# A change to a kernel

A Trainium2 kernel in Tile. Each change is traced through the code before it is run; then its result is given, and at the end why.

## The inputs

From the reference program:

~~~python
D_MODEL = 1024
BATCH = 1
SEQ = 2048
DEPTH = 2
GRID_W = 64
NA_HEADS = 8
NA_HEAD_DIM = 64
NA_WIN_ROWS = 8
NA_WIN_COLS = 16
NA_QBLOCK = 16
NA_KBLOCK = NA_QBLOCK + NA_WIN_COLS
WIDTH_A = NA_HEADS * NA_HEAD_DIM
GLA_HEADS = 4
GLA_DK = 64
GLA_DV = 128
GLA_RANK = 16
GLA_GATE_NORM = 16.0
WIDTH_B = GLA_HEADS * GLA_DV
HGRN_HEADS = 4
HGRN_DIM = 128
WIDTH_C = HGRN_HEADS * HGRN_DIM
SSD_HEADS = 8
SSD_HEAD_DIM = 64
SSD_GROUPS = 2
SSD_STATE = 128
SSD_CONV = 4
SSD_CHUNK = 64
WIDTH_D = SSD_HEADS * SSD_HEAD_DIM
SSD_CONV_CH = WIDTH_D + 2 * SSD_GROUPS * SSD_STATE
CONV_PAD = (SSD_CONV // 2, (SSD_CONV - 1) // 2)
REC_CHUNK = 16
N_EVEN = (DEPTH + 1) // 2
N_ODD = DEPTH // 2
EVEN_SPLITS = (WIDTH_A, WIDTH_A, WIDTH_A, WIDTH_A, GLA_HEADS * GLA_DK, GLA_HEADS * GLA_DK, WIDTH_B, WIDTH_B, GLA_RANK, GLA_RANK)
ODD_SPLITS = (WIDTH_C, WIDTH_C, WIDTH_C, WIDTH_C, WIDTH_C, WIDTH_D, SSD_CONV_CH, SSD_HEADS, SSD_HEADS)
DEEPNORM_ALPHA = (2 * DEPTH) ** 0.25
~~~

The reference program's inputs, by name, type and shape:

~~~text
x: float32 [1, 2048, 1024]
c: float32 [1, 1024]
ada_w: float32 [2, 1024, 3072]
ada_b: float32 [2, 3072]
ln_g: float32 [2, 1024]
ln_b: float32 [2, 1024]
e_w_in: float32 [1, 1024, 3616]
e_rpb: float32 [1, 8, 15, 31]
e_gla_w_up: float32 [1, 2, 16, 256]
e_gla_b: float32 [1, 2, 256]
e_gla_norm_g: float32 [1, 128]
e_w_out: float32 [1, 1024, 1024]
o_w_in: float32 [1, 1024, 4112]
hgrn_lb: float32 [2, 512]
o_hgrn_norm_g: float32 [1, 128]
o_conv_w: float32 [1, 4, 1024]
o_conv_b: float32 [1, 1024]
o_dt_bias: float32 [1, 2, 8]
o_a_log: float32 [1, 2, 8]
o_d_skip: float32 [1, 8]
o_ssm_norm_g: float32 [1, 512]
o_w_out: float32 [1, 1024, 1024]
~~~

## The kernel

This version passes the check below. Parts that the changes do not touch are left out, as marked.

~~~python
import math
from contextlib import ExitStack
import numpy as np
import concourse.bass as bass
import concourse.tile as tile
from concourse import mybir
from concourse._compat import with_exitstack
F32 = mybir.dt.float32
F32R = mybir.dt.float32r
I32 = mybir.dt.int32
AF = mybir.ActivationFunctionType
ALU = mybir.AluOpType
AX = mybir.AxisListType
PSUM = bass.MemoryType.PSUM
DRAM = bass.MemoryType.DRAM
P = 128
S = 2048
D = 1024
ND = D // P
NT = S // P
NG = S // 512
ALPHA = 4.0 ** 0.25
class Env:
    pass
# ... lines 25 to 73 left out
def gate_row(e, pool, tags, bank, gcol):
# ... lines 75 to 79 left out
    gate = pool.tile([P, D], F32, name="gate", tag=gtag, bufs=gbufs)
# ... lines 81 to 86 left out
class InProj:
    def __init__(self, e, x_dram, cols, w_flat, hp, wpools, sp, ps):
        self.e, self.x, self.cols, self.w = e, x_dram, cols, w_flat
        self.hp, self.wpools, self.sp, self.ps = hp, wpools, sp, ps
        self.hH, self.hL = [None, None], [None, None]
        self.turnw = 0
    def turned(self, half, g, d0, bank=None, xt=None):
        e, nc = self.e, self.e.nc
        r0 = half * HALF + g * 512
        if xt is None:
            xt = self.wpools[0].tile([P, 4, 2 * P], F32, name="xt", tag="wraw", bufs=e.raw_bufs)
        nc.sync.dma_start(xt, self.x[r0:r0 + 512, d0 * P:(d0 + 2) * P].rearrange("(t p) c -> p t c", p=P))
        pts = []
        for k in range(2):
            pt = bank("pt") if bank else self.ps.tile([P, 512], F32, name="pt", tag="o", bufs=e.o_bufs)
            for i in range(4):
                nc.tensor.transpose(pt[:, i * P:(i + 1) * P], xt[:, i, k * P:(k + 1) * P], e.ident)
            pts.append(pt)
        return pts
    def modulated(self, g, d, pt, act=False):
        e, nc, cols = self.e, self.e.nc, self.cols
        if d == 0:
            self.hH[g] = self.hp.tile([P, ND, 512], F32R, name="hH", tag=f"hH{g}")
            self.hL[g] = self.hp.tile([P, ND, 512], F32R, name="hL", tag=f"hL{g}")
        hH, hL = self.hH[g], self.hL[g]
        hf = self.sp.tile([P, 512], F32, name="hf", tag="st", bufs=e.st_bufs)
        if act:
            nc.scalar.activation(hf, pt, AF.Identity, bias=cols[:, d:d + 1], scale=cols[:, 8 + d:9 + d])
        else:
            nc.vector.tensor_scalar(hf, pt, cols[:, 8 + d:9 + d], cols[:, d:d + 1], ALU.mult, ALU.add)
        nc.scalar.copy(hH[:, d, :], hf)
        (nc.vector if d % 2 and not act else nc.gpsimd).tensor_sub(hL[:, d, :], hf, hH[:, d, :].bitcast(F32))
    def build(self, half, g, xtile=None, bank=None):
        for d0 in range(0, ND, 2):
            for k, pt in enumerate(self.turned(half, g, d0, bank=bank, xt=xtile and xtile(d0 // 2))):
                self.modulated(g, d0 + k, pt)
            yield
    def load(self, u):
        h, l, parts = self.loading(u)
        run(parts)
        return h, l
    def loading(self, u):
        e, nc, n = self.e, self.e.nc, u["n"]
        wp = self.wpools[self.turnw]
        self.turnw ^= 1
        h = wp.tile([P, ND * n], F32R, name="wh", tag="wh", bufs=1)
        l = wp.tile([P, ND * n], F32R, name="wl", tag="wl", bufs=1)
        def parts():
            src = self.w[u["w0"]:u["w0"] + P * ND * n].rearrange("(p x) -> p x", p=P)
            m = ND * n // 2
            for j in range(2):
                raw = self.wpools[0].tile([P, m], F32, name="wraw", tag="wraw", bufs=e.raw_bufs)
                sl = slice(j * m, (j + 1) * m)
                nc.sync.dma_start(raw, src[:, sl])
                nc.scalar.copy(h[:, sl], raw)
# ... lines 142 to 148 stand in the diff
        sl = slice(i * P, (i + 1) * P)
        for d in range(ND):
            if u["kind"] == "ch":
                ops = ((wh[:, d, sl], hH[:, d, :]), (wh[:, d, sl], hL[:, d, :]), (wl[:, d, sl], hH[:, d, :]))
                oo = o
            else:
                ops = ((hH[:, d, sl], wh[:, d, :]), (hH[:, d, sl], wl[:, d, :]), (hL[:, d, sl], wh[:, d, :]))
# ... lines 156 to 169 stand in the diff
            run(self.blocks(u, w, half, g))
    def start(self, u0, u1, tile, pbank, ada):
        e, nc = self.e, self.e.nc
        w = [[self.wpools[x].tile([P, ND, 256], F32R, name=nm, tag=nm, bufs=1) for nm in ("wh", "wl")] for x in range(2)]
        os = [[pbank("o" + u["name"]) for _ in range(2)] for u in (u0, u1)]
        more = self.build(0, 1, lambda n: tile([P, 4, 2 * P], "xt%d" % n))
        for p in range(ND // 2):
            ds = slice(2 * p, 2 * p + 2)
            pts = self.turned(0, 0, 2 * p, pbank, tile([P, 4, 2 * P], "xt"))
            with e.tc.high_priority(offset=100):
                ada(p)
            raw = tile([P, 2, 2, 256], "w0")
            for x, u in enumerate((u0, u1)):
                src = self.w[u["w0"]:u["w0"] + P * ND * 256].rearrange("(p d n) -> p d n", p=P, d=ND)
                nc.sync.dma_start(raw[:, x], src[:, ds])
                nc.scalar.copy(w[x][0][:, ds], raw[:, x])
                nc.gpsimd.tensor_sub(w[x][1][:, ds], raw[:, x], w[x][0][:, ds].bitcast(F32))
            for k, pt in enumerate(pts):
                self.modulated(0, 2 * p + k, pt, True)
            if p == ND // 2 - 1:
                next(more)
                next(more)
            for d in range(2 * p, 2 * p + 2):
                hH, hL = self.hH[0][:, d, :], self.hL[0][:, d, :]
                for x in range(2):
                    wh, wl = w[x]
                    for i in range(2):
                        sl = slice(i * P, (i + 1) * P)
                        for m, (a, b) in enumerate(((wh[:, d, sl], hH), (wh[:, d, sl], hL), (wl[:, d, sl], hH))):
                            nc.tensor.matmul(os[x][i], a, b, start=d == 0 and m == 0, stop=d == ND - 1 and m == 2)
        run(more)
        for x, u in enumerate((u0, u1)):
            for i in range(2):
                u["evac"](self, i, 0, os[x][i])
        yield
        for x, u in enumerate((u0, u1)):
            run(self.blocks(u, w[x], 0, 1))
        yield
    def turn(self, t0, t1, half, u0, u1, nxt, xtile, bank):
        w0, w1 = self.load(t0), self.load(t1)
        run(self.blocks(t0, w0, half, 0))
        run(self.blocks(t1, w1, half, 0))
        mix(self.build(nxt, 0, xtile, bank), self.blocks(t0, w0, half, 1))
        w0 = self.load(u0)
        run(self.blocks(t1, w1, half, 1))
        w1 = self.load(u1)
        mix(self.build(nxt, 1, xtile, bank), self.blocks(u0, w0, nxt, 0))
        run(self.blocks(u1, w1, nxt, 0))
        run(self.blocks(u0, w0, nxt, 1))
        run(self.blocks(u1, w1, nxt, 1))
# ... lines 220 to 225 stand in the diff
        for g in list(gs):
            if next(g, gs) is gs:
                gs.remove(g)
def ch_evac(e, dsts, funcs, scales, order=None):
    nc = e.nc
    def evac(ip, b, t0, o):
        st = ip.sp.tile([P, 512], F32, name="st", tag="st", bufs=e.st_bufs)
        so = st
        if order == "q":
            so = st.rearrange("p (n r c) -> p r n c", n=4, c=16)
            o = o.rearrange("p (r n c) -> p r n c", n=4, c=16)
        elif order == "k":
            so = st.rearrange("p (b c r) -> p b r c", b=2, r=4)
# ... lines 239 to 244 left out
        else:
            nc.scalar.activation(so, o, funcs[b], scale=scales[b])
        nc.sync.dma_start(dsts[b][:, t0:t0 + 512], st)
    return evac
def tok_evac(e, dst, n, func=AF.Copy, extra=None, tiles=False):
    nc, pair = e.nc, []
    def evac(ip, t0, o):
        k = t0 // P % 2
        if k == 0:
            pair[:] = [ip.sp.tile([P, 2, 256], F32, name="st", tag="st", bufs=e.st_bufs)]
        st = pair[0][:, k]
        if func == AF.Copy and k:
            nc.vector.tensor_copy(st, o[:, :256])
        elif func == AF.Silu and e.silu_by_sigmoid:
            nc.scalar.activation(st, o[:, :256], AF.Sigmoid)
            nc.vector.tensor_tensor(st, st, o[:, :256], ALU.mult)
        else:
            nc.scalar.activation(st, o[:, :256], func)
        if tiles:
            t1 = t0 - k * P
            nc.sync.dma_start(dst[t1:t1 + 2 * P, :].rearrange("(c r) n -> r c n", r=4)[2 * k:2 * k + 2], st)
        elif k:
            nc.sync.dma_start(dst[t0 - P:t0 + P, :].rearrange("(k p) c -> p k c", p=P), pair[0])
        if extra is not None:
            extra(ip, t0, o[:, 256:n])
    return evac
CH = 128
SC = 4
SW = SC * CH
NSEG = S // SW
def view(t, off, dims, p0=0, p1=P):
    a = t[p0:p1]
    return bass.AP(tensor=a.tensor, offset=a.offset + off, ap=[list(a.ap[0])] + [list(d) for d in dims])
class Rec:
    def __init__(self, e, pool, ps, heads, gcol, diag_scale, cd, name):
        self.e, self.pool, self.ps, self.heads, self.gcol = e, pool, ps, heads, gcol
        self.diag_scale, self.name, self.cd, self.od = diag_scale, name, cd, 1 - cd
        dr = e.dram
        self.opart = [[dr.tile([P, SW], F32, name=f"op{name}_{h}_{s}") for s in range(NSEG)] for h in range(len(heads))]
        self.qu = [dr.tile([P, 2, SW], F32, name=f"qu{name}_{s}") for s in range(NSEG)]
        self.deco = e.const.tile([P, NSEG * SC], F32, name=f"decb{name}")
        self.ca = None
        self.cb = None
    def bank(self, name):
        return self.ps.tile([P, 512], F32, name=name, tag="rg", bufs=self.e.rg_bufs)
    def blocks(self, lhs, rhs):
        nc = self.e.nc
        self.e.turn ^= 1
        pts = [self.ps.tile([P, SC, 32], F32, name="fine", tag=f"rf{hi}{self.e.turn}", bufs=1)
               for hi in range(len(self.heads))]
        for c in range(SC):
            for hi, (p0, k, *_r) in enumerate(self.heads):
                for b in range(4):
                    col = c * CH + b * 32
                    nc.tensor.matmul(pts[hi][b * 32:(b + 1) * 32, c, :], lhs(p0, k, col, b), rhs(p0, k, col, b),
                                     start=True, stop=True, tile_position=(p0, b * 32))
        return pts
    def pass_a(self, sg, prepared, v_load, par):
        e, nc, pool, heads = self.e, self.e.nc, self.pool, self.heads
# ... lines 304 to 306 left out
        T = pool.tile([P, 2 * SW], F32, name="T", tag=f"T{par}", bufs=1)
        S32 = pool.tile([P, nh, SC, 32], F32, name="S32", tag=f"S32{par}", bufs=1)
        Sf = pool.tile([P, nh, SC, CH], F32, name="Sf", tag=f"Sf{par}", bufs=1)
        pt = self.blocks(lambda p0, k, col, b: q[p0:p0 + k, col:col + 32],
                         lambda p0, k, col, b: kd[p0:p0 + k, col:col + 32])
        for hi in range(nh):
            nc.scalar.activation(S32[:, hi], pt[hi], AF.Copy, scale=self.diag_scale)
        tcur, toff, nb, tnext = F, 0, SW, 0
        for lev in range(7):
# ... lines 316 to 344 left out
            else:
                pts = [self.bank("l64")[:, :SC * 64].rearrange("p (c i) -> p c i", c=SC) for _ in heads]
# ... lines 347 to 368 left out
            tcur, toff, nb = T, tnext, n2
# ... lines 370 to 373 left out
        KT = pool.tile([P, 2, SC, CH], F32, name="KT", tag="KT", bufs=e.kt_bufs)
# ... lines 375 to 396 left out
        before = self.scan(pool, "stw", e.stw_bufs, "ca", cd, lambda c: T[:, toff + (1 - cd) * SC + c:][:, :1],
                           lambda c: pus[cd][:, c, :])
# ... lines 399 to 408 left out
        for hi, po in enumerate(pos):
            oo = pool.tile([P, SW], F32, name="oo", tag="uo", bufs=e.oo_bufs)
            nc.scalar.copy(oo, po.rearrange("p c v -> p (c v)"))
            nc.sync.dma_start(self.opart[hi][sg], oo)
    def scan(self, pool, tag, bufs, ctag, d, dec, u):
# ... lines 414 to 416 left out
        order = list(range(SC)) if d == 0 else list(range(SC - 1, -1, -1))
        st = [getattr(self, ctag)] + [stw[:, x, :] for x in range(SC - 1)] + [nxt]
        before = {}
# ... lines 420 to 437 left out
        before = rc.scan((tags[x]["stwb"][2:] or [pool])[0], *tags[x]["stwb"][:2], "cb", rc.od, lambda c: rc.deco[:, sg * SC + c:sg * SC + c + 1],
                         lambda c: qu[:, 1, c, :])
        mine = []
        for hi, (p0, k, gate, y) in enumerate(rc.heads):
# ... lines 442 to 465 left out
        py = bank("pyb")
# ... lines 467 to 470 left out
def hgrn_prep(e, pool, q_d, z_d, lb, ub):
    nc = e.nc
    def prep(sg):
        cs = slice(sg * SW, (sg + 1) * SW)
        q = pool.tile([P, SW], F32, name="q", tag="q", bufs=1)
        nc.sync.dma_start(q, q_d[:, cs])
        F = pool.tile([P, 2 * SW], F32, name="F", tag="F", bufs=2)
# ... lines 478 to 483 left out
        nc.scalar.activation(Kp, Kp, AF.Sigmoid, scale=-1.0)
# ... lines 485 to 491 left out
def gla_prep(e, pool, bank, q_d, k_d, lr_d, wup, bcol):
    nc = e.nc
    def prep(sg):
        cs = slice(sg * SW, (sg + 1) * SW)
        q = pool.tile([P, SW], F32, name="q", tag="q", bufs=2)
        nc.sync.dma_start(q, q_d[:, cs])
        F = pool.tile([P, 2 * SW], F32, name="F", tag="F", bufs=2)
# ... lines 499 to 510 left out
        for d in range(2):
            nc.tensor.matmul(pzs[d], wup[32 * d:32 * d + 16], lr[32 * d:32 * d + 16], start=True, stop=True,
                             tile_position=(32 * d, 0))
        for d in range(2):
            o = (1 - d) * SW
            pz = pzs[d]
            nc.vector.tensor_scalar(m[:, o:o + SW], pz, bcol[:, d:d + 1], 0.0, ALU.add, ALU.min)
            nc.scalar.activation(F[:, o:o + SW], pz, AF.Abs, bias=bcol[:, d:d + 1])
        nc.scalar.activation(F, F, AF.Exp, scale=-1.0)
        nc.scalar.activation(F, F, AF.Ln, bias=1.0)
        nc.gpsimd.tensor_tensor(m, m, F, ALU.subtract)
        nc.scalar.activation(F, m, AF.Exp, scale=1.0 / 16.0)
        nc.vector.tensor_tensor(Q.rearrange("p (a b) -> p a b", a=2), F.rearrange("p (a b) -> p a b", a=2),
                                q.unsqueeze(1).broadcast_to([P, 2, SW]), ALU.mult)
        return q, F, Q, Kp, kd
    return prep
def v_loader(e, pool, v_d, n):
    nc = e.nc
    def v_load(sg):
        v = pool.tile([P, SC, n], F32, name="v", tag="v", bufs=e.v_bufs)
        nc.sync.dma_start(v, v_d[sg * SW:(sg + 1) * SW, :].rearrange("(c p) n -> p c n", p=P))
        return v
    return v_load
NA_R0 = (0, 4, 12, 20)
NA_NR = (12, 16, 16, 12)
NA_RT = (0, 1, 1, 2)
NA_C0 = (0, 8, 24, 40)
NA_W = (24, 32, 32, 24)
NA_CT = (0, 1, 1, 2)
NA_TOFF = {}
_o = 0
for _rt, _nr in ((0, 12), (1, 16), (2, 12)):
    for _ct, _w in ((0, 24), (1, 32), (2, 24)):
        NA_TOFF[_rt, _ct] = _o
        _o += _nr * _w
NA_TAB = _o
def na_index():
    idx = np.full((P, NA_TAB), -1, np.int64)
    for rg in (0, 1, 3):
        for n in (0, 1, 3):
            off = NA_TOFF[NA_RT[rg], NA_CT[n]]
            for qi in range(P):
                r, c = 8 * rg + qi // 16, 16 * n + qi % 16
                rs = min(max(r - 4, 0), 24)
                cs = min(max(c - 8, 0), 48)
                for kr in range(rs, rs + 8):
                    for kc in range(cs, cs + 16):
# ... lines 558 to 640 stand in the diff
        for c in range(ND):
            raw = pool.tile([P, D], F32, name="woraw", tag=tag, bufs=2)
            nc.sync.dma_start(raw, w_dram[c * P:(c + 1) * P, :])
            nc.vector.tensor_tensor(raw, raw, gate, ALU.mult)
            nc.scalar.copy(wH[c], raw)
            nc.gpsimd.tensor_sub(wL[c], raw, wH[c].bitcast(F32))
    return w
def gated_ahead(e, pool, tag, w_dram, gate, name):
    nc = e.nc
    wd = e.dram.tile([P, ND, D], F32, name=f"wo{name}")
    for c in range(ND):
        raw = pool.tile([P, D], F32, name="woraw", tag=tag, bufs=2)
        nc.sync.dma_start(raw, w_dram[c * P:(c + 1) * P, :])
        nc.vector.tensor_tensor(raw, raw, gate, ALU.mult)
        nc.sync.dma_start(wd[:, c], raw)
    def w(wH, wL):
        for c in range(ND):
            raw = wL[c].bitcast(F32)
            nc.sync.dma_start(raw, wd[:, c])
            nc.scalar.copy(wH[c], raw)
            (nc.vector if c % 2 else nc.gpsimd).tensor_sub(wL[c], raw, wH[c].bitcast(F32))
    return w
class OutProj:
    def __init__(self, e, pool, wtile, lntile, bank, w, lng_d, lnb_d, y_d, x_d, out_d):
        nc = e.nc
        self.e, self.pool, self.bank = e, pool, bank
        self.y, self.x, self.out = y_d, x_d, out_d
        ws = [[wtile(x, h) for x in range(2)] for h in range(2)]
        self.wH, self.wL = ([ws[c // 4][x][:, c % 4] for c in range(ND)] for x in range(2))
        self.lntile = lntile
        w(self.wH, self.wL)
        self.ln, self.ln_d = None, (lng_d, lnb_d)
    def tiles(self, ts, late=None):
# ... lines 674 to 685 stand in the diff
            if c == d:
                continue
            if c == c0 and ready is not None:
                src = ready
            else:
                src = yr[:, c:d]
                nc.sync.dma_start(src, self.y[c * P:d * P, sl].rearrange("(c p) t -> p c t", p=P))
            nc.scalar.copy(yH[:, c:d], src)
            nc.vector.tensor_sub(yL[:, c:d], src, yH[:, c:d].bitcast(F32))
        r = pool.tile([P, D], F32, name="r", tag="xr", bufs=3)
        nc.sync.dma_start(r, self.x[sl, :])
        if self.ln is None:
            self.ln = []
            for n, d in zip(("lng", "lnb"), self.ln_d):
                self.ln.append(self.lntile(n))
# ... lines 701 to 715 stand in the diff
        nc.gpsimd.tensor_scalar(rs[:, 0:1], mv[:, 1:2], 1e-5, None, ALU.add)
        nc.gpsimd.tensor_tensor(rs[:, 0:1], rs[:, 0:1], e.mhalf[:, 0:1], ALU.pow)
        for n in range(2):
            ns = slice(n * 512, (n + 1) * 512)
            nc.vector.scalar_tensor_tensor(r[:, ns], r[:, ns], mv[:, 0:1], lng[:, ns], ALU.subtract, ALU.mult)
            nc.scalar.activation(r[:, ns], r[:, ns], AF.Copy, scale=rs[:, 0:1])
            (nc.vector if last else nc.gpsimd).tensor_tensor(r[:, ns], r[:, ns], lnb[:, ns], ALU.add)
            if last:
# ... lines 724 to 729 stand in the diff
        self.e, self.dz, self.y, self.gcol = e, dz, y_d, gcol
        self.cur = {}
        dr = e.dram
        self.xc = dr.tile([P, 4, S], F32, name="xc")
        self.tok = dr.tile([S, 768], F32, name="xtok")
        self.sbd = [dr.tile([P, 512], F32, name=f"sbd{c}") for c in range(NC)]
    def prepare(self, pool, dtb_d, alog_d, dskip_d):
        nc = self.e.nc
        self.row = pool.tile([P, 16], F32, name="dtrow")
        nc.sync.dma_start(self.row, dtb_d.broadcast_to([P, 16]))
        self.nea = pool.tile([P, 16], F32, name="nea")
        nc.sync.dma_start(self.nea, alog_d.broadcast_to([P, 16]))
        nc.scalar.activation(self.nea, self.nea, AF.Exp)
        nc.vector.tensor_scalar(self.nea, self.nea, -1.0, None, ALU.mult)
        self.dskip = pool.tile([P, 8], F32, name="dskip")
        nc.sync.dma_start(self.dskip, dskip_d.broadcast_to([P, 8]))
# ... lines 746 to 749 left out
        self.ed = {nm: t(f"ed{nm}", 8) for nm in ("kf", "qf", "kb", "qb")}
    def steps(self, pool, tp, bank, dt_raw, half):
        e, nc = self.e, self.e.nc
        n = NC // 2
        hs = slice(half * n, (half + 1) * n)
        dt = self.dt[:, hs]
        bc = lambda r: r.unsqueeze(1).broadcast_to([P, n, 16])
        z = tp[:, 0]
        nc.vector.tensor_tensor(z, dt_raw[:, hs], bc(self.row), ALU.add)
        ab = tp[:, 1]
        nc.scalar.activation(ab, z, AF.Abs)
        nc.scalar.activation(ab, ab, AF.Exp, scale=-1.0)
        s = tp[:, 2]
        nc.vector.tensor_scalar(s, ab, 2.0, None, ALU.add)
        nc.vector.reciprocal(s, s)
        nc.vector.tensor_tensor(s, s, ab, ALU.mult)
        s2 = tp[:, 3]
        nc.vector.tensor_tensor(s2, s, s, ALU.mult)
        h = ab
        nc.vector.tensor_scalar(h, s2, 2.0 / 17.0, None, ALU.mult)
        for m in (15, 13, 11, 9, 7, 5, 3):
            nc.vector.scalar_tensor_tensor(h, h, 2.0 / m, s2, ALU.add, ALU.mult)
        nc.vector.scalar_tensor_tensor(h, h, 2.0, s, ALU.add, ALU.mult)
        nc.vector.scalar_tensor_tensor(dt, z, 0.0, h, ALU.max, ALU.add)
        a = z
        nc.vector.tensor_tensor(a, dt, bc(self.nea), ALU.mult)
        nc.scalar.copy(self.aHr[:, hs], a)
        nc.vector.tensor_tensor(self.aL[:, hs], a, self.aH[:, hs], ALU.subtract)
        for nm, m, d in (("kf", "gt", 0), ("qf", "le", 0), ("kb", "lt", 1), ("qb", "ge", 1)):
            pt = bank("sp")
            nc.tensor.matmul(pt[:, :n * 8], e.tri[m], a[:, :, d * 8:(d + 1) * 8], start=True, stop=True)
            t = self.ed[nm][:, hs]
            nc.scalar.activation(t, pt[:, :n * 8].rearrange("p (c h) -> p c h", h=8), AF.Exp)
            if nm[0] == "k":
                nc.vector.tensor_tensor(t, t, dt[:, :, d * 8:(d + 1) * 8], ALU.mult)
        pt = bank("sp")
        nc.tensor.matmul(pt[:, :n * 16], e.ones, a.rearrange("p c h -> p (c h)"), start=True, stop=True)
        nc.scalar.activation(self.tot[:, hs].rearrange("p c h -> p (c h)"), pt[:, :n * 16], AF.Exp)
# ... lines 788 to 827 left out
    def update(self, c, d, x, b, pool, bank, xw=None):
# ... lines 829 to 845 left out
    def local(self, c, pool, bank):
        e, nc = self.e, self.e.nc
        cs = slice(c * P, (c + 1) * P)
# ... lines 849 to 883 left out
    def forward(self, c, pool, bank):
        e, nc = self.e, self.e.nc
        cs = slice(c * P, (c + 1) * P)
# ... lines 887 to 892 left out
        py = bank("py")
# ... lines 894 to 899 left out
        for d, st in ((0, self.sf), (1, sb)):
# ... lines 901 to 915 left out
        nc.scalar.activation(t, acc, AF.Square, accum_out=ss)
        nc.gpsimd.tensor_scalar(ss, ss, 1.0 / 512, 1e-6, ALU.mult, ALU.add)
        nc.gpsimd.tensor_tensor(ss, ss, e.mhalf[:, 0:1], ALU.pow)
        nc.scalar.activation(acc, acc, AF.Copy, scale=ss)
        pt = bank("pt")
        for i in range(4):
            nc.tensor.transpose(pt[:, i * P:(i + 1) * P], acc[:, i * P:(i + 1) * P], e.ident)
        yo = pool.tile([P, 4, P], F32, name="syo", tag="kd", bufs=1)
# ... lines 924 to 946 left out
def unit_table(us):
    t, off = {}, 0
    for nm, kind, cols in us:
# ... lines 950 to 954 left out
    for _, _, cols in us:
# ... lines 956 to 959 left out
def trunk(ctx, tc, i, out):
# ... lines 961 to 964 left out
    cp = e.const = ctx.enter_context(tc.tile_pool(name="const", bufs=1, reuse_waits="tile"))
    dr = e.dram = ctx.enter_context(tc.tile_pool(name="dram", bufs=1, space=DRAM))
# ... lines 967 to 970 left out
    e.ident = const("ident", [P, P])
# ... lines 972 to 987 left out
    def banks(pool, tag, bufs):
        return lambda name: pool.tile([P, 512], F32, name=name, tag=tag, bufs=bufs)
    e.silu_by_sigmoid = False
    U = unit_table(e_units())
    chd = lambda n: dr.tile([P, S], F32, name=n)
    aq, ak, ag = ([chd(f"a{x}{h}") for h in range(4)] for x in "qkg")
    bq, bk = ([chd(f"b{x}{h}") for h in range(2)] for x in "qk")
    bg = [chd(f"bg{h}") for h in range(4)]
    av, bv = ([dr.tile([S, 256], F32, name=f"{x}v{h}") for h in range(2)] for x in "ab")
# ... lines 997 to 1001 left out
    ip = InProj(e, i["x"], None, i["e_w"], opened("hp0", "left"), [opened("wa0", "left"), opened("wb0", "left")],
# ... lines 1003 to 1006 left out
    ip.cols = cp.tile([P, 2 * ND], F32, name="modc0")
    def first(shape, name):
        tag, bufs = ("acc", 2) if name == "acc" else ("adw", 1 if name == "xt3" else 16)
# ... lines 1010 to 1013 left out
    st = ip.start(U["bqk0"], U["bqk1"], first,
                  lambda n: tps.tile([P, 512], F32, name=n, tag="pt" if n == "pt" else "oa", bufs=2 if n == "pt" else 4),
# ... lines 1016 to 1023 left out
    mp = opened("gla", "right")
    mps = opened("glaps", "right", space=PSUM)
# ... lines 1026 to 1037 left out
    for t in range(2):
        U[f"bv{t}"]["evac"] = tok_evac(e, bv[t], 272, extra=lr_extra(t))
        U[f"av{t}"]["evac"] = tok_evac(e, av[t], 256, tiles=True)
        U[f"bg{t}"]["evac"] = ch_evac(e, bg[2 * t:2 * t + 2], [AF.Silu] * 2, [1.0] * 2)
        U[f"ag{t}"]["evac"] = ch_evac(e, ag[2 * t:2 * t + 2], [AF.Silu] * 2, [1.0] * 2)
        U[f"aq{t}"]["evac"] = ch_evac(e, aq[2 * t:2 * t + 2], [C] * 2, [0.125] * 2, "q")
        U[f"ak{t}"]["evac"] = ch_evac(e, ak[2 * t:2 * t + 2], [C] * 2, [1.0] * 2, "k")
    recs = [Rec(e, mp, mps, [(64 * j, 64, bg[2 * t + j], y[512 + (2 * t + j) * P:512 + (2 * t + j + 1) * P])
                             for j in range(2)], gg, 2.0, 0, f"g{t}") for t in range(2)]
    preps = [gla_prep(e, mp, recs[t].bank, bq[t], bk[t], lr, gw[:, t * P:(t + 1) * P], gb[:, t, :])
             for t in range(2)]
    vls = [v_loader(e, mp, bv[t], 256) for t in range(2)]
    btags = [{"qul": (f"T{t}", 1), "stwb": (f"qm{t}", 1), "sq": (f"S32{t}", 1),
              "opl": (("F", "Kp")[t], 2), "gt": (("Q", "kd")[t], 2)} for t in range(2)]
    def units(names, half):
        for nm in names.split():
            ip.unit(U[nm], half)
    next(st)
    obank = banks(ip.ps, "o", 2)
    ad0 = ada_cols(e, adp, 1, obank, csil, i["ada_w"][0], i["ada_bc"][0], (2,), "g")
    ad1 = ada_cols(e, adp, 1, obank, csil, i["ada_w"][1], i["ada_bc"][1], (0, 1, 2), "1")
    gcol0, cols1 = next(ad0), next(ad1)
    for half in range(2):
        units("bv0 bv1", half)
        segs = [(sg, t) for sg in (2 * half, 2 * half + 1) for t in range(2)]
        ready = [preps[t](sg) for sg, t in segs[:2]]
        for x, (sg, t) in enumerate(segs):
            with tc.high_priority(offset=2000):
                recs[t].pass_a(sg, ready[x], vls[t], t)
                if x + 2 < len(segs):
                    ready.append(preps[segs[x + 2][1]](segs[x + 2][0]))
        if half == 0:
            next(ad0)
            for nms in ("bg0 bg1", "ag0 ag1", "aq0 ak0"):
                units(nms, 0)
                if next(ad0, None) is None:
                    next(ad1)
                next(ad1)
            units("aq1 ak1", 0)
            ip.turn(U["av0"], U["av1"], 0, U["bqk0"], U["bqk1"], 1,
                    lambda n: adp.tile([P, 4, 2 * P], F32, name="xt", tag="adw", bufs=1), banks(mps, "rg", 2))
    run(ad1)
    units("bg0 bg1 aq0", 1)
    for sg, nms in ((3, "ak0"), (2, "av0"), (1, "aq1"), (0, "")):
        with tc.high_priority(offset=2000):
            pass_b(e, recs, sg, mp, banks(mps, "rg", 2), btags)
        units(nms, 1)
# ... lines 1085 to 1112 stand in the diff
    e.o_bufs, e.st_bufs = 2, 3
    U = unit_table(o_units())
    bank = banks(opened("pt1", "right", space=PSUM), "pt", 4)
    mix(ip.build(1, 0, bank=bank), op.tiles((3, 2), (3, 4)))
    mix(ip.build(1, 1, bank=bank), op.tiles((1, 0), (3, 4)))
    w0 = ip.load(U["qf0"])
    closed("pt1", "po0", "pw0", "pops0")
    e.silu_by_sigmoid = True
    cq, cg = ([chd(f"c{x}{h}") for h in range(4)] for x in "qg")
    cz = [dr.tile([P, 2, S], F32, name=f"cz{h}") for h in range(4)]
    xbc = [chd(f"xbc{j}") for j in range(8)]
    ci = [dr.tile([S, 256], F32, name=f"ci{h}") for h in range(2)]
# ... lines 1125 to 1130 left out
    for m in ("gt", "lt"):
        e.trir[m] = cp.tile([P, P], F32R, name=f"r_{m}")
        nc.scalar.copy(e.trir[m], e.tri[m])
# ... lines 1134 to 1140 left out
    mx = lp.tile([P, 4], F32, name="mx")
    nc.vector.tensor_tensor(mx, hl[:, 0], hl[:, 1], ALU.max)
    nc.vector.tensor_tensor(hl, hl, mx.unsqueeze(1).broadcast_to([P, 2, 4]), ALU.subtract)
    nc.scalar.activation(hl, hl, AF.Exp)
    nc.vector.tensor_tensor(mx, hl[:, 0], hl[:, 1], ALU.add)
    nc.vector.reciprocal(mx, mx)
    nc.vector.tensor_tensor(hl, hl, mx.unsqueeze(1).broadcast_to([P, 2, 4]), ALU.mult)
    nc.vector.tensor_tensor(lb, hl[:, 0], hl[:, 1], ALU.add)
    nc.vector.tensor_tensor(lb, lb, hl[:, 0], ALU.subtract)
    nc.vector.tensor_scalar(ub, lb, -1.0, 1.0, ALU.mult, ALU.add)
# ... lines 1151 to 1155 left out
    ip.wpools[1] = opened("wb1", "left")
    kp = opened("conv", "left")
    mp = opened("hgrn", "left")
    mps = opened("hgrnps", "left", space=PSUM)
# ... lines 1160 to 1184 left out
    def back(sg):
# ... lines 1186 to 1188 left out
    def steps(half):
        with tc.high_priority(offset=2000):
            sd.steps(sp, mp.tile([P, 4, NC // 2, 16], F32, name="dtt", tag="KT", bufs=1), xbank, dt_raw, half)
# ... lines 1192 to 1194 left out
    def bbank(name):
        return mps.tile([P, 512], F32, name=name, tag="rg" if name == "pob" else "sd", bufs=2)
# ... lines 1197 to 1203 left out
    gate = gate_row(e, mp, (("T0", 1), ("T1", 1)), lambda n: mps.tile([P, 512], F32, name=n, tag="rf00", bufs=1), cols1[:, 2 * ND:])
    wout1 = gated_ahead(e, mp, "Q", i["o_w_out"], gate, "1")
    units("ci0", 1)
    hgrn(0, 1)
    units("qf1", 1)
    hgrn(1, 1)
    units("ci1 qf2 b1", 1)
    hgrn(2, 1)
    units("qf3", 1)
    hgrn(3, 1)
    units("x0 x1 x2 x3", 1)
    sd.prepare(sp, i["dt_bias"], i["a_log"], i["d_skip"])
    steps(1)
    conv(3)
    back(3)
    units("g0 g1", 1)
    ip.turn(U["dz0"], U["dz1"], 1, U["qf0"], U["b0"], 0, lambda n: mp.tile([P, 4, 2 * P], F32, name="xt", tag=f"T{n % 2}", bufs=1), banks(mps, "rg", 2))
    units("ci0", 0)
    hgrn(0, 0)
    units("qf1", 0)
    hgrn(1, 0)
    units("g0 ci1", 0)
    steps(0)
    units("x0 x1 x2 x3", 0)
# ... lines 1228 to 1230 left out
    back(2)
    conv(1)
    units("qf2", 0)
    back(1)
    units("b1", 0)
    conv(0)
    units("qf3", 0)
    hgrn(2, 0)
    hgrn(3, 0)
    back(0)
    units("g1", 0)
    late = []
    late.append((U["dz0"], ip.load(U["dz0"])))
    run(ip.blocks(*late[-1], 0, 0))
    late.append((U["dz1"], ip.load(U["dz1"])))
    run(ip.blocks(*late[-1], 0, 0))
    other(2, 0)
    for u, w in late:
        run(ip.blocks(u, w, 0, 1))
# ... lines 1250 to 1255 stand in the diff
        tag, bufs = pbank[name]
        return mps.tile([P, 512], F32, name=name, tag=tag, bufs=bufs)
    ftags = [{"qul": ("F", 2), "stwb": ("stw", 1), "sq": ("S320", 1), "og": ("KT", 1)},
             {"qul": ("F", 2), "stwb": ("stwb", 1, wp), "sq": ("S321", 1), "opl": ("uo", 1), "gt": ("q", 1)}]
    sd.local(0, mp, sbank)
    sd.local(1, mp, sbank)
    op = OutProj(e, wp, lambda x, h: ip.hp.tile([P, ND // 2, D], F32R, name=f"wo{x}{h}", tag=f"h{'HL'[x]}{h}"),
                 lambda n: mp.tile([P, D], F32, name=n, tag="Kp", bufs=2), obank,
                 wout1, i["ln_g"][1], i["ln_b"][1], y, x1, out)
    for c in range(NC):
        if 0 < c < NC - 1:
            sd.local(c + 1, mp, sbank)
        if c % 4 == 1 and c < 12:
            other(2, c // 4 + 1, ftags)
        op.tile(c, (4, 8), c == NC - 1, sd.forward(c, mp, sbank))
    closed("po1", "pops1", "hp1", "hgrn", "hgrnps", "conv", "wb1", "hgrnc", "ssdc")
def layout(inp):
# ... lines 1273 to 1286 left out
    r["na_tab"] = np.ascontiguousarray(flat[:, na_index()])
# ... lines 1288 to 1300 left out
    r["ident"] = np.eye(P, dtype=np.float32)
# ... lines 1302 to 1326 left out
~~~

## The check

Each version is built for the chip and then run in the instruction-level simulator with its race detector on. The run must end, and the outputs must be finite and agree with the reference within bounds. A version can fail by a data race, a semaphore race, a deadlock, NaN or inf, wrong values, a read of memory that it has not written, or a refusal by the build. The simulator fills memory that was never written with NaN and refuses most reads of bytes that still belong to an earlier tile. Tile gives a tile its slot at its first write; tiles of one tag take their slots in the order in which the code first writes them, while other ready work may be reordered; a deadlock over slots is found when the kernel is built. The race detector takes semaphore waits and drains, with what follows from them, as order. Queue order serves between TensorE's matmuls and transposes, except in the row-tile case below; on another engine it does not order a compute instruction's write after an earlier compute instruction's read, whatever the distance. It also counts as data races, when nothing orders them, two engines on one PSUM bank and 32-partition quadrant, reads included; two matmuls from different row tiles of one tiling mode into one bank and quadrant; and two Pool instructions in which different Q7 cores both read or both write the same 16 partitions, the cores being counted from each operand's start partition. A wait on an engine's compute instruction covers its earlier compute instructions. Most reads of SBUF or PSUM bytes last written under another tensor's name are refused, padding included.

## Change 1, to the kernel above

~~~diff
--- before.py
+++ after.py
@@ -142,7 +142,7 @@
                 (nc.vector if e.wl_dve else nc.gpsimd).tensor_sub(l[:, sl], raw, h[:, sl].bitcast(F32))
                 yield
         return *(t.rearrange("p (d n) -> p d n", d=ND) for t in (h, l)), parts()
-    def block(self, u, wh, wl, half, g, i):
+    def block(self, u, wh, wl, half, g, i, fine=False):
         e, nc, n = self.e, self.e.nc, u["n"]
         hH, hL = self.hH[g], self.hL[g]
         o = self.ps.tile([P, 512], F32, name="o" + u["name"], tag="o", bufs=e.o_bufs)
@@ -156,14 +156,22 @@
                 oo = o[:, :n]
             for m, (a, b) in enumerate(ops):
                 nc.tensor.matmul(oo, a, b, start=d == 0 and m == 0, stop=d == ND - 1 and m == 2)
+            if fine and d % 2 and d < ND - 1:
+                yield
         if u["kind"] == "ch":
             u["evac"](self, i, half * HALF + g * 512, oo)
         else:
             u["evac"](self, half * HALF + g * 512 + i * P, oo)
-    def blocks(self, u, w, half, g):
+    def blocks(self, u, w, half, g, fine=False):
         for i in range(u["n"] // P if u["kind"] == "ch" else 4):
-            self.block(u, *w, half, g, i)
+            yield from self.block(u, *w, half, g, i, fine)
             yield
+    def fine(self, u, half):
+        def steps():
+            w = self.load(u)
+            for g in range(2):
+                yield from self.blocks(u, w, half, g, True)
+        return steps(), 8 * (u["n"] // P if u["kind"] == "ch" else 4)
     def unit(self, u, half):
         w = self.load(u)
         for g in range(2):
@@ -220,6 +228,17 @@
 def run(g):
     for _ in g:
         pass
+def weave(back, n, *fronts):
+    fronts = [s for f in fronts for s in [f]]
+    steps = sum(k for _, k in fronts)
+    gen = (x for f, _ in fronts for x in f)
+    done = 0
+    for j in range(n):
+        next(back, None)
+        while done * n < (j + 1) * steps:
+            done += 1
+            next(gen, None)
+    run(gen)
 def mix(*gs):
     gs = list(gs)
     while gs:
@@ -558,83 +577,121 @@
                         p = ((kr - NA_R0[rg]) // 4 * NA_W[n] + kc - NA_C0[n]) * 4 + kr % 4
                         idx[qi, off + p] = (kr - r + 7) * 31 + (kc - c + 15)
     return idx
-def na_block(e, pool, ps, bank, rg, hp, q_d, k_d, v_d, vcol, gate_d, tab_d, y_d):
-    nc = e.nc
-    nr = NA_NR[rg]
-    nb = nr // 4
-    ts_ = slice(rg * 512, (rg + 1) * 512)
-    k0 = NA_R0[rg] * 64
-    rt = NA_RT[rg]
-    q = pool.tile([P, 512], F32, name="naq", tag="naq", bufs=1)
-    nc.sync.dma_start(q, q_d[:, ts_])
-    k = pool.tile([P, 1024], F32, name="nak", tag="nak", bufs=1)
-    nc.sync.dma_start(k[:, :nr * 64], k_d[:, k0:k0 + nr * 64])
-    gate = pool.tile([P, 512], F32, name="nag", tag="nag", bufs=2)
-    nc.sync.dma_start(gate, gate_d[:, ts_])
-    o0, o1 = NA_TOFF[rt, 0], NA_TOFF[rt, 2] + nr * 24
-    tabs = []
-    for h in range(2):
-        t = pool.tile([P, 1280], F32, name="nat", tag="nat", bufs=2)
-        nc.sync.dma_start(t[:, :o1 - o0], tab_d[2 * hp + h, :, o0:o1])
-        tabs.append(t)
-    vs = pool.tile([P, 4, 4, P], F32, name="nav", tag="nav", bufs=2)
-    vt = v_d[k0:k0 + nr * 64, vcol:vcol + P].rearrange("(b x) d -> x b d", x=256)
-    for n in range(4):
-        nc.sync.dma_start(vs[:4 * NA_W[n], n, :nb, :], vt[4 * NA_C0[n]:4 * (NA_C0[n] + NA_W[n])])
-    qH = pool.tile([P, 512], F32R, name="qH", tag="qH", bufs=2)
-    qL = pool.tile([P, 512], F32R, name="qL", tag="qL", bufs=2)
-    kH = pool.tile([P, 1024], F32R, name="kH", tag="kH", bufs=2)
-    kL = pool.tile([P, 1024], F32R, name="kL", tag="kL", bufs=2)
-    nc.scalar.copy(qH, q)
-    nc.vector.tensor_sub(qL, q, qH.bitcast(F32))
-    nc.scalar.copy(kH[:, :nr * 64], k[:, :nr * 64])
-    nc.vector.tensor_sub(kL[:, :nr * 64], k[:, :nr * 64], kH[:, :nr * 64].bitcast(F32))
-    kHv, kLv = (t.rearrange("p (b x) -> p b x", x=256) for t in (kH, kL))
-    yp = ps.tile([P, 4, P], F32, name="nay", tag="nay", bufs=e.nay_bufs)
-    for h in range(2):
-        p0 = 64 * h
-        sl = slice(p0, p0 + 64)
-        mx = pool.tile([P, 4], F32, name="namx", tag="namx", bufs=3)
-        sm = pool.tile([P, 4], F32, name="nasm", tag="nasm", bufs=3)
-        pr = []
+class Na:
+    LAG = (0, 2, 3)
+    def __init__(self, e, pool, ps, bank, tab_d, src):
+        self.e, self.pool, self.ps, self.bank, self.tab, self.src = e, pool, ps, bank, tab_d, src
+    def block(self, rg, hp):
+        e, nc, pool = self.e, self.e.nc, self.pool
+        b = Env()
+        b.rg, b.hp = rg, hp
+        b.q, b.k, v_d, vcol, b.gate_d, b.y = self.src(hp)
+        b.nr, b.nb, b.rt = NA_NR[rg], NA_NR[rg] // 4, NA_RT[rg]
+        k0 = NA_R0[rg] * 64
+        b.ts, b.ks = slice(rg * 512, (rg + 1) * 512), slice(k0, k0 + b.nr * 64)
+        b.vs = vs = pool.tile([P, 4, 4, P], F32, name="nav", tag="nav", bufs=2)
+        vt = v_d[b.ks, vcol:vcol + P].rearrange("(b x) d -> x b d", x=256)
+        b.kb = []
         for n in range(4):
-            w = NA_W[n]
-            nk = nr * w
-            off = NA_TOFF[rt, NA_CT[n]] - o0
-            sc = bank("nas")
-            qs = slice(n * P, (n + 1) * P)
-            ks = (slice(0, nb), slice(4 * NA_C0[n], 4 * (NA_C0[n] + w)))
-            for m, (a, b) in enumerate(((qH, kHv), (qH, kLv), (qL, kHv))):
-                nc.tensor.matmul(sc[:, :nk], a[sl, qs], b[sl, ks[0], ks[1]], start=m == 0, stop=m == 2,
-                                 tile_position=(p0, 0))
-            p = pool.tile([P, 512], F32, name="nap", tag="nap", bufs=e.nap_bufs)
-            nc.vector.tensor_tensor_reduce(p[:, :nk], sc[:, :nk], tabs[h][:, off:off + nk], -1.0, 3.0e38,
-                                           ALU.add, ALU.min, mx[:, n:n + 1])
-            nc.scalar.activation(p[:, :nk], p[:, :nk], AF.Exp, bias=mx[:, n:n + 1], scale=-1.0,
-                                 accum_out=sm[:, n:n + 1])
-            pr.append(p)
+            w4 = 4 * NA_W[n]
+            kb = w4 if b.nb * w4 % P else P
+            b.kb.append(kb)
+            for j in range(b.nb * w4 // kb):
+                at = j * kb
+                while at < (j + 1) * kb:
+                    r, x = divmod(at, w4)
+                    m = min(w4 - x, (j + 1) * kb - at)
+                    nc.sync.dma_start(vs[at - j * kb:at - j * kb + m, n, j, :],
+                                      vt[4 * NA_C0[n] + x:4 * NA_C0[n] + x + m, r])
+                    at += m
+        return b
+    def head(self, b, h):
+        e, nc, pool = self.e, self.e.nc, self.pool
+        s = Env()
+        hs, nk = slice(64 * h, 64 * h + 64), b.nr * 64
+        q = pool.tile([P, 512], F32, name="naq", tag="naq", bufs=1)
+        k = pool.tile([P, 1024], F32, name="nak", tag="nak", bufs=1)
+        for o in range(2):
+            os_ = slice(64 * o, 64 * o + 64)
+            nc.sync.dma_start(q[os_], b.q[hs, b.ts])
+            nc.sync.dma_start(k[os_, :nk], b.k[hs, b.ks])
+        s.o0, o1 = NA_TOFF[b.rt, 0], NA_TOFF[b.rt, 2] + b.nr * 24
+        s.tab = pool.tile([P, 1280], F32, name="nat", tag="nat", bufs=2)
+        nc.sync.dma_start(s.tab[:, :o1 - s.o0], self.tab[2 * b.hp + h, :, s.o0:o1])
+        s.q = pool.tile([P, 512], F32R, name="qS", tag="qS", bufs=2)
+        kH = pool.tile([P, 1024], F32R, name="kH", tag="kH", bufs=2)
+        kL = pool.tile([P, 1024], F32R, name="kL", tag="kL", bufs=2)
+        nc.scalar.copy(s.q, q)
+        nc.vector.tensor_sub(s.q[64:], q[64:], s.q[64:].bitcast(F32))
+        nc.scalar.copy(kH[:, :nk], k[:, :nk])
+        nc.vector.tensor_sub(kL[:, :nk], k[:, :nk], kH[:, :nk].bitcast(F32))
+        s.k = [t.rearrange("p (b x) -> p b x", x=256) for t in (kH, kL)]
+        s.mx = pool.tile([P, 4], F32, name="namx", tag="namx", bufs=3)
+        s.sm = pool.tile([P, 4], F32, name="nasm", tag="nasm", bufs=3)
+        s.p, s.pts = [None] * 4, [None] * 4
+        return s
+    def scores(self, b, h, s, n):
+        nc, w = self.e.nc, NA_W[n]
+        nk = b.nr * w
+        off = NA_TOFF[b.rt, NA_CT[n]] - s.o0
+        sc = self.bank("nas")
+        for m, k in enumerate(s.k):
+            nc.tensor.matmul(sc[:, :nk], s.q[:, n * P:(n + 1) * P], k[:, :b.nb, 4 * NA_C0[n]:4 * (NA_C0[n] + w)],
+                             start=m == 0, stop=m == 1)
+        p = s.p[n] = self.pool.tile([P, 512], F32, name="nap", tag="nap", bufs=self.e.nap_bufs)
+        mx, sm = s.mx[:, n:n + 1], s.sm[:, n:n + 1]
+        nc.vector.tensor_tensor_reduce(p[:, :nk], sc[:, :nk], s.tab[:, off:off + nk], -1.0, 3.0e38, ALU.add, ALU.min, mx)
+        nc.scalar.activation(p[:, :nk], p[:, :nk], AF.Exp, bias=mx, scale=-1.0, accum_out=sm)
         nc.vector.reciprocal(sm, sm)
-        for n in range(4):
-            w = NA_W[n]
-            nk = nr * w
-            p = pr[n]
-            nc.gpsimd.tensor_tensor(p[:, :nk], p[:, :nk], sm[:, n:n + 1].broadcast_to([P, nk]), ALU.mult)
-            pt = ps.tile([P, 4, P], F32, name="napt", tag="napt", bufs=e.napt_bufs)
-            for b in range(nb):
-                nc.tensor.transpose(pt[:4 * w, b, :], p[:, b * 4 * w:(b + 1) * 4 * w], e.ident)
-            pts = pool.tile([P, 4, P], F32, name="napts", tag="napts", bufs=3)
-            if n % 2:
-                nc.vector.tensor_copy(pts[:4 * w, :nb], pt[:4 * w, :nb])
-            else:
-                nc.scalar.copy(pts[:4 * w, :nb], pt[:4 * w, :nb])
-            for b in range(nb):
-                nc.tensor.matmul(yp[sl, n, :], vs[:4 * w, n, b, p0:p0 + 64], pts[:4 * w, b, :],
-                                 start=b == 0, stop=b == nb - 1, tile_position=(0, p0))
-    yo = pool.tile([P, 512], F32, name="nayo", tag="nayo", bufs=2)
-    gv = gate.rearrange("p (r n c) -> p n r c", n=4, c=16)
-    nc.vector.tensor_tensor(yo.rearrange("p (r n c) -> p n r c", n=4, c=16),
-                            yp.rearrange("p n (r c) -> p n r c", c=16), gv, ALU.mult)
-    nc.sync.dma_start(y_d[:, ts_], yo)
+        nc.gpsimd.tensor_tensor(p[:, :nk], p[:, :nk], sm.broadcast_to([P, nk]), ALU.mult)
+    def turned(self, b, h, s, n):
+        e, nc, kb = self.e, self.e.nc, b.kb[n]
+        nj = b.nr * NA_W[n] // kb
+        pt = self.ps.tile([P, 4, P], F32, name="napt", tag="napt", bufs=e.napt_bufs)
+        for j in range(nj):
+            nc.tensor.transpose(pt[:kb, j, :], s.p[n][:, j * kb:(j + 1) * kb], e.ident)
+        pts = s.pts[n] = self.pool.tile([P, 4, P], F32, name="napts", tag="napts", bufs=3)
+        if n % 2:
+            nc.vector.tensor_copy(pts[:kb, :nj], pt[:kb, :nj])
+        else:
+            nc.scalar.copy(pts[:kb, :nj], pt[:kb, :nj])
+    def values(self, b, h, s, n):
+        e, nc, kb = self.e, self.e.nc, b.kb[n]
+        nj = b.nr * NA_W[n] // kb
+        if n == 0:
+            s.yp = self.ps.tile([P, 4, P], F32, name="nay", tag="nay", bufs=e.nay_bufs)
+            if h == 0:
+                b.gate = self.pool.tile([P, 512], F32, name="nag", tag="nag", bufs=2)
+                nc.sync.dma_start(b.gate, b.gate_d[:, b.ts])
+                b.yo = self.pool.tile([P, 512], F32, name="nayo", tag="nayo", bufs=2)
+        for j in range(nj):
+            nc.tensor.matmul(s.yp[:, n, :], b.vs[:kb, n, j, :], s.pts[n][:kb, j, :], start=j == 0, stop=j == nj - 1)
+        if n == 3:
+            sl = slice(64 * h, 64 * h + 64)
+            nc.vector.tensor_tensor(b.yo[sl].rearrange("p (r n c) -> p n r c", n=4, c=16),
+                                    s.yp[sl].rearrange("p n (r c) -> p n r c", c=16),
+                                    b.gate[sl].rearrange("p (r n c) -> p n r c", n=4, c=16), ALU.mult)
+            if h:
+                nc.sync.dma_start(b.y[:, b.ts], b.yo)
+    def steps(self, blocks):
+        heads = [(x, h) for x in range(len(blocks)) for h in range(2)]
+        bs, hs = {}, {}
+        def fetch(y):
+            if y < len(heads):
+                x, h = heads[y]
+                if h == 0:
+                    bs[x] = self.block(*blocks[x])
+                hs[y] = self.head(bs[x], h)
+        stages = tuple(zip(self.LAG, (self.scores, self.turned, self.values)))
+        fetch(0)
+        for j in range(4 * len(heads) + self.LAG[-1]):
+            if j % 4 == 1:
+                fetch(j // 4 + 1)
+            for lag, stage in stages:
+                y, n = divmod(j - lag, 4)
+                if 0 <= y < len(heads):
+                    stage(bs[heads[y][0]], heads[y][1], hs[y], n)
+                yield
 def gated(e, pool, tag, w_dram, gate):
     nc = e.nc
     def w(wH, wL):
@@ -674,12 +731,14 @@
         for t in ts:
             self.tile(t, late)
             yield
-    def tile(self, t, late=None, last=False, ready=None):
+    def tile(self, *a, **k):
+        run(self.steps(*a, **k))
+    def steps(self, t, late=None, last=False, ready=None, across=False):
         e, nc, pool = self.e, self.e.nc, self.pool
         sl = slice(t * P, (t + 1) * P)
         c0, c1 = late or (ND, ND)
         yr = pool.tile([P, c0 if ready is not None else ND, P], F32, name="yr", tag="yr", bufs=2)
-        yH = pool.tile([P, ND, P], F32R, name="yH", tag="yH", bufs=1)
+        yH = pool.tile([P, ND, P], F32R, name="yH", tag="yH", bufs=e.y_bufs)
         yL = pool.tile([P, ND, P], F32R, name="yL", tag="yL", bufs=1)
         order = [*range(c0), *range(c1, ND), *range(c0, c1)]
         for c, d in ((0, c0), (c1, ND), (c0, c1)):
@@ -701,15 +760,22 @@
                 nc.sync.dma_start(self.ln[-1], d.broadcast_to([P, D]))
         lng, lnb = self.ln
         st = pool.tile([P, 2, 6], F32, name="bst", tag="bst", bufs=2)
-        for n in range(2):
+        os, k = {}, 0
+        ops = ((yH, self.wH), (yH, self.wL), (yL, self.wH))
+        cut = ND - (c1 - c0)
+        prods = [(c, m) for cs in (order[:cut], order[cut:]) for ms in ((0, 1), (2,)) for c in cs for m in ms]
+        for x, n in [(x, n) for x in range(24) for n in range(2)] if across else [(x, n) for n in range(2) for x in range(24)]:
             ns = slice(n * 512, (n + 1) * 512)
-            o = self.bank("oo")
-            for c in order:
-                for m, (a, b) in enumerate(((yH, self.wH), (yH, self.wL), (yL, self.wH))):
-                    nc.tensor.matmul(o, a[:, c, :], b[c][:, ns], start=c == order[0] and m == 0,
-                                     stop=c == order[-1] and m == 2)
-            nc.vector.scalar_tensor_tensor(r[:, ns], r[:, ns], ALPHA, o, ALU.mult, ALU.add)
-            nc.vector.bn_stats(st[:, n], r[:, ns])
+            c, m = prods[x]
+            if x == 0:
+                os[n] = self.bank("oo")
+            nc.tensor.matmul(os[n], ops[m][0][:, c, :], ops[m][1][c][:, ns], start=x == 0, stop=x == 23)
+            k += 1
+            if k % 2 == 0 and k < 48:
+                yield
+            if x == 23:
+                nc.vector.scalar_tensor_tensor(r[:, ns], r[:, ns], ALPHA, os[n], ALU.mult, ALU.add)
+                nc.vector.bn_stats(st[:, n], r[:, ns])
         mv = pool.tile([P, 2], F32, name="mv", tag="mv", bufs=2)
         nc.vector.bn_aggr(mv, st)
         rs = pool.tile([P, 2], F32, name="rs", tag="rs", bufs=2)
@@ -724,6 +790,7 @@
                 nc.sync.dma_start(self.out[sl, ns], r[:, ns])
         if not last:
             nc.sync.dma_start(self.out[sl, :], r)
+        yield
 NC = S // P
 class Ssd:
     def __init__(self, e, gcol, dz, y_d):
@@ -1085,28 +1152,26 @@
     closed("gla", "glaps", "adp")
     mp = opened("na", "right")
     mps = opened("naps", "right", space=PSUM)
-    e.nap_bufs, e.napt_bufs, e.nay_bufs = 6, 2, 1
-    def na(rg, hp):
-        na_block(e, mp, mps, banks(mps, "nas", 3), rg, hp, aq[hp], ak[hp], av[hp // 2], (hp % 2) * P, ag[hp], i["na_tab"],
-                 y[hp * P:(hp + 1) * P])
-    units("ak1 ag0", 1)
-    na(3, 0)
-    units("av1", 1)
-    na(3, 1)
-    units("ag1", 1)
+    e.nap_bufs, e.napt_bufs, e.nay_bufs, e.y_bufs = 6, 2, 2, 2
+    na = Na(e, mp, mps, banks(mps, "nas", 2), i["na_tab"],
+            lambda hp: (aq[hp], ak[hp], av[hp // 2], (hp % 2) * P, ag[hp], y[hp * P:(hp + 1) * P]))
+    na = na.steps([(rg, hp) for rg in (3, 2, 1, 0) for hp in range(4)])
+    units("ag0", 1)
+    weave(na, 36, ip.fine(U["ak1"], 1), ip.fine(U["av1"], 1))
+    weave(na, 24, ip.fine(U["ag1"], 1))
     closed("pp0", "sp0", "wb0", "wa0", "hp0", "glac")
     wwp = opened("pw0", "left")
     wp = opened("po0", "left")
     obank = banks(opened("pops0", "left", space=PSUM), "oo", 2)
-    na(3, 2)
-    na(3, 3)
     gate = gate_row(e, wp, (("xr", 3), ("xr", 3)), obank, gcol0)
     op = OutProj(e, wp, lambda x, h: wwp.tile([P, ND // 2, D], F32R, name=f"wo{x}{h}"),
                  lambda n: wp.tile([P, D], F32, name=n), obank, gated(e, wp, "yr", i["e_w_out"], gate), i["ln_g"][0], i["ln_b"][0], y, i["x"], x1)
-    for rg in (2, 1, 0):
-        for hp in range(4):
-            na(rg, hp)
-            op.tile(4 * (rg + 1) + 3 - hp)
+    for _ in range(36):
+        next(na)
+    for t in range(15, 4, -1):
+        weave(na, 24 if t > 7 else 32, (op.steps(t, *(((3, 4), False, None, True) if t % 4 == 3 else ())), 24))
+    run(na)
+    op.tile(4)
     closed("na", "naps")
     ip = InProj(e, x1, cols1, i["o_w"], opened("hp1", "right"), [opened("wa1", "right"), None], opened("sp1", "right"),
                 opened("pp1", "right", space=PSUM))
@@ -1250,6 +1315,7 @@
     closed("pp1", "sp1", "wa1")
     wp = opened("po1", "right")
     obank = banks(opened("pops1", "right", space=PSUM), "oo", 2)
+    e.y_bufs = 1
     sd.kp = kp
     pbank = {"pcb": ("rf00", 1), "pt": ("rf00", 1), "pd": ("rf01", 1), "py": ("rg", 2), "pin": ("sd", 2), "pu": ("sd", 2)}
     def sbank(name):
~~~

### Trace

1. Hunks in order.
 - `block` becomes a generator with `fine`. `blocks` delegates to it, and `fine(u, half)` returns a generator with a step count. PSUM tag `o` is unchanged.
 - `weave` is new and interleaves one generator with others in program order.
 - `na_block` becomes class `Na`: tags nav 2, naq 1, nak 1, nat 2, qS 2 (replacing qH and qL), kH 2, kL 2, nap, napts 3, nag 2, nayo 2, and PSUM nas, napt, nay.
 - `OutProj.tile` now drains `steps`. yH takes `e.y_bufs`, and products are reordered through `prods` and `across`.
 - The trunk sets nas 2, nay 2, y_bufs 2, and schedules attention against the projections and output tiles with counts 36, 24, 36, 24 and 32. Later `e.y_bufs = 1`.

2. `block`: with `fine` it yields after d = 1, 3, 5, and `blocks` yields once after the evacuation, so 4 per block. A "ch" unit with n = 256 gives 2 blocks x 2 groups x 4 = 16, and `8 * (u["n"] // P)` is 16. A token unit gives 4 x 2 x 4 = 32, which matches `8 * 4`. With `fine=False` no inner yield fires and the old order stands.

3. Scores. `q[os_]` receives the same 64 head rows in both halves. The scalar copy rounds all 128 rows, then `tensor_sub(s.q[64:], q[64:], s.q[64:]...)` turns the lower half into the residual. Input and output are the same elements and both SBUF inputs start at partition 64, one quadrant. kH and kL are duplicated in both halves, so two K=128 matmuls give (qH+qL)kH + (qH+qL)kL. The moving size is at most 4*128 = 512, one bank. Values are sound.

4. Value blocks. rg 3, n = 0: nb 3, w4 96, 288 % 128 = 32, so kb = 96 and nj = 3. rg 2, n = 0: nb 4, 384 % 128 = 0, so kb = 128 and nj = 3. There j = 0 copies at=0..95 from r=0, then at=96..127 from r=1, x=0..31; j = 1 starts at 128, r=1, x=32. That matches contiguous slices of `s.p[n]`. n = 1 has w4 128, one run each. Every row `vs[:kb, n, j]` that is read has been written. Unequal kb still starts at row 0, so no second row tile arises.

5. PSUM. nas 2 + napt 2 + nay 2 = 6, as 3 + 2 + 1 was, plus 2 for `o` or `oo`. In yp each n finishes its j group before the next n starts, so clearing the bank's bits (the Trainium skill, PSUM page) loses no partial sum. With `across`, n = 0 and n = 1 hold separate `oo` banks, both available. yp computes 128 rows per head, and only the head's own 64 are read.

6. Slots. Head y+1 is fetched at j = 4y+1, while head y-1 had its last score at j = 4y-1, so two bufs of kH, kL, qS and nat suffice. Block x+1 is fetched at j = 8x+5, and block x-1 ends its values at 8x+2, so nav 2 suffices. nap lives from lag 0 to lag 2, within 6 slots. napts lives from lag 2 to 3, within 3. No cycle appears.

7. Space. Attention loses 4 KiB (qH+qL 8 KiB to qS 4 KiB). The output pool gains 4 KiB for yH. While both are open the sum is unchanged. Later the output pool stands beside ip1: `raw_bufs` and const are left out, so that total cannot be formed.

8. `Na.steps` yields once per stage, three per j, even when the index is out of range. The first weave runs 36 steps, j = 0..11. Fetches there: heads 1, 2, 3 at j = 1, 5, 9, thus blocks (3,0) and (3,1) only, using av[0], ak[0], ak[1], whose half 1 units ran before. The second weave covers j = 12..19. `fetch(4)` at j = 13 reads av[1] and ak[2], and `run(gen)` has already finished ak1 and av1. ag[2] is read at values for head 4, j = 19, step 23 of that weave. By step 22 the front has had ceil(23*16/24) = 16 nexts, so its last evacuation is already issued. This closes with no room to spare.

9. Does an output tile read y before attention writes it? The store `nc.sync.dma_start(b.y[:, b.ts], b.yo)` runs in `values` with h = 1, n = 3. For block x that is head 2x+1, so j = 4(2x+1)+3+3 = 8x+10. Block (3,3) is x = 3, stored at j = 34, third stage, which is the 105th `next`.
 Before the tiles: 36 + 24 + 36 = 96 nexts, so j = 0..31 only. Blocks x = 0, 1, 2 are stored (j = 10, 18, 26); x = 3 is not.

10. Following `weave(na, 24, (op.steps(15, (3, 4), ...), 24))`: at j = 0 one `next(back)` does the 97th step (scores of j = 32), then `0 < 24` gives one `next(gen)`. That first step of tile 15 runs all code up to `k == 2`, including the whole loop `for c, d in ((0, c0), (c1, ND), (c0, c1))`. Its third pass does `nc.sync.dma_start(src, self.y[c * P:d * P, sl]...)` with c = 3, d = 4: rows 384..511, tokens 1920..2047.
 The only attention writer of those rows and tokens is block (3,3), whose store comes 8 nexts later.

11. Could `late=(3, 4)` defer it? It places chunk 3 last in `prods`, but the load is issued before the first yield. Dependencies follow program order, so the later store merely waits for this read. No earlier write fills these bytes: `recs` use y rows from 512 up, and no printed line initialises the attention rows. The load therefore takes never-written DRAM into yr, then yH and yL.

12. Middle and last trips: tile 11 starts with 96 + 96 + 1 = 193 nexts, but block x = 7 stores at j = 66, the 201st. Tile 7 starts with 289, but x = 11 stores at j = 98, the 297th. Tiles 14 and 10 come after those stores. So the same early read occurs three times, on each `t % 4 == 3`. The total is 393 steps; 384 are consumed, and `run(na)` drains 9 before tile 4.

13. `OutProj.steps` yields 23 times inside plus one, 24, as passed. The 24 products of a tile are each used once, starting at x == 0 and stopping at x == 23. `tile` drains with `run`, so later callers keep their behaviour.

14. Weighing: slots, banks, operand rules and projection order hold. The early read of y rows 384..511 is fixed by program order and so certain on every schedule. Its first effect should be a read of never-written memory; the NaN it carries would follow into x1 and the outputs, so NaN is the alternative label. A build refusal over the unformed space total remains a lesser possibility. The forecast is failure by the unwritten read at tile 15.

Verdict before the run: it reads memory that it has not written, or goes out of bounds (chance of passing: 4 in 100).

### Result

The version produced NaN or inf.

~~~text
NonfiniteError: y_66 has 16384 nan elements, 100%
~~~

## Trying a fix

Step 10 found it, with step 12's two repeats: 16384 = 128 x 128 is the late chunk of `y` that tile 15 loads. A repair must issue that load after the store; its first product, `x == 21`, comes late enough, so the weave counts can stay.

~~~diff
--- before.py
+++ after.py
@@ -742,7 +742,7 @@
         yL = pool.tile([P, ND, P], F32R, name="yL", tag="yL", bufs=1)
         order = [*range(c0), *range(c1, ND), *range(c0, c1)]
-        for c, d in ((0, c0), (c1, ND), (c0, c1)):
+        def part(c, d):
             if c == d:
-                continue
+                return
             if c == c0 and ready is not None:
                 src = ready
@@ -752,4 +752,8 @@
             nc.scalar.copy(yH[:, c:d], src)
             nc.vector.tensor_sub(yL[:, c:d], src, yH[:, c:d].bitcast(F32))
+        part(0, c0)
+        part(c1, ND)
+        if not across:
+            part(c0, c1)
         r = pool.tile([P, D], F32, name="r", tag="xr", bufs=3)
         nc.sync.dma_start(r, self.x[sl, :])
@@ -768,4 +772,6 @@
             ns = slice(n * 512, (n + 1) * 512)
             c, m = prods[x]
+            if across and x == 3 * cut and n == 0:
+                part(c0, c1)
             if x == 0:
                 os[n] = self.bank("oo")
~~~

The late load moves to a tile's 22nd step, after 118, 214 and 317 nexts of `na` for tiles 15, 11 and 7; the stores are the 105th, 201st and 297th. Other callers keep their order. The longer wait holds `yL`, `yr` and both `oo` banks, but attention needs none of them, so no slot cycle is expected. A race hidden behind the early stop is the main remaining risk. Chance of passing: 82 in 100.

The patched version passed the check.

The run confirms that loading chunk 3 just before its first product makes the version pass; it was not run on a chip. The patch cures the fault with the attention steps and both weave counts kept. In program order that load, its copy and its subtraction now directly precede `x == 21`. Tiles 11 and 7 pass through the same lines, so no other place needs mending. No run tested one hunk alone.

## Why change 1 failed

The rule comes from the code: a load sees only stores that the program issues before it. Before the change, `na(3, 2)` and `na(3, 3)` stood ahead of the first output tile, and each later group's four `na(rg, hp)` calls were issued before that group's own output tiles began, so plain program order protected the same load. A chip would be harmed too: the load takes whatever DRAM held (not run).

The trace in hindsight. The cause was right; steps 9, 10 and 12 decided it, and their counts hold. Step 14 had the event right and the label wrong: the first effect was the read of never-written memory, but the check reported it as NaN, the alternative label, in `y` itself, before x1 or the outputs. Step 8 is false where it says "no room to spare": the front evacuates the last tokens of `ag[2]` in its 12th `next`, at step 16 of that weave, and they are read at step 23; the 16th `next` evacuates `ag[3]`. Step 13 is too broad: `tile` still finishes before it returns, but `prods` gives later callers a new product order too. Step 11 leaned on the left-out allocation of `y` and unseen writers; the message supports it. Step 7 left the later space total open; the build went through, so that doubt is settled. The patched version removes the early reads at all three tiles, and the run passed with no further fault behind them.

To carry over. When a producer and a consumer are interleaved by step counts, count the producer's steps up to its store against the consumer's first load, not its first use: deferring the products does not defer the load issued before the first `yield`.
